# A change to a kernel

A Trainium2 kernel in raw Bass. Each change is traced through the code before it is run; then its result is given, and at the end why.

## The inputs

From the reference program:

~~~python
D_MODEL = 1024
BATCH = 1
SEQ = 128
DEPTH = 2
DEC_BATCH = 1
DEC_SEQ = 512
PAST_LEN = 128
GRID_W = 64
N_HEADS = 8
N_KV = 2
HEAD_DIM = 64
GQA = N_HEADS // N_KV
WINDOW = 128
BLOCK = 128
ATT_SCALE = HEAD_DIM ** -0.5
ROPE_BASE = 10000.0
ROPE_PAIRS = HEAD_DIM // 4
DN_HEADS = 4
DK = 128
DV = 128
DN_CONV = 5
CHUNK = 64
N_DIR = 2
ATT_Q = N_HEADS * HEAD_DIM
ATT_KV = N_KV * HEAD_DIM
DN_QK = DN_HEADS * DK
DN_V = DN_HEADS * DV
DN_CONV_CH = 2 * DN_QK + DN_V
MIX_WIDTH = ATT_Q + DN_V
IN_DIM = ATT_Q + 2 * ATT_KV + DN_CONV_CH + DN_V + 2 * N_DIR * DN_HEADS
SPLIT_POINTS = (ATT_Q, ATT_Q + ATT_KV, ATT_Q + 2 * ATT_KV, ATT_Q + 2 * ATT_KV + DN_CONV_CH,
                ATT_Q + 2 * ATT_KV + DN_CONV_CH + DN_V,
                ATT_Q + 2 * ATT_KV + DN_CONV_CH + DN_V + N_DIR * DN_HEADS)
N_EXPERTS = 16
N_GROUPS = 4
EXPERTS_PER_GROUP = N_EXPERTS // N_GROUPS
TOP_K = 2
D_FF = 512
EPS = 1e-6
kernel_name = "hybrid_swa_gdn_grouped_moe_diffusion_step"
~~~

## The kernel

This version passes the check below. Parts that the changes do not touch are left out, as marked.

~~~python
from contextlib import ExitStack
import concourse.bass as bass
from concourse import mybir
import math
import numpy as np
ALU = mybir.AluOpType
ACT = mybir.ActivationFunctionType
AX = mybir.AxisListType
F32 = mybir.dt.float32
I32 = mybir.dt.int32
F32R = mybir.dt.float32r
P = 128
D = 1024
KD = D // P
# ... lines 15 to 19 left out
NH, NKV, HD = 8, 2, 64
GQA = NH // NKV
NDIR, DH, DK = 2, 4, 128
# ... lines 23 to 25 left out
ATT_Q, ATT_KV = NH * HD, NKV * HD
# ... lines 27 to 32 left out
FF = 512
KF = FF // P
# ... lines 35 to 40 left out
PIECES, PIECE = 6, 2048
# ... lines 42 to 78 left out
    at, cols, out = 0, {}, []
# ... lines 80 to 93 left out
class Phase:
# ... lines 95 to 98 left out
    def sem(self, name):
        s = self.ctx.enter_context(self.nc.semaphore(f"{self.name}_{name}_{self.l}"))
        self.sems.append(s)
        return s
# ... lines 103 to 114 left out
        self.eng, self.sem, self.n = eng, sem, 0
# ... lines 116 to 119 left out
def col(ap, n=P):
# ... lines 121 to 128 left out
        self.G, self.A, self.bank = G, A, bank
# ... lines 130 to 168 left out
def setup_phase(nc, A, G):
    with ExitStack() as ctx:
        ph = Phase(nc, ctx, "setup")
# ... lines 172 to 174 left out
        first = FirstRows(ph, G, A, 2)
# ... lines 176 to 224 left out
                dve.tensor_copy(G.beforeb[:, :], G.c("before"))
# ... lines 226 to 235 left out
def x_stats(ph, G, l, act, junk, ready):
    sq, lns = ph.sem("x_sq_done"), ph.sem("x_ln_done")
# ... lines 238 to 246 left out
class Adaln:
    def __init__(self, ph, G, A, l, which, hi_of, lo_of, rows, junk):
        self.ph, self.G, self.A, self.l, self.which, self.hi_of, self.lo_of = ph, G, A, l, which, hi_of, lo_of
# ... lines 250 to 252 left out
        self.scaled, self.h_ready = ph.sem("h_scaled"), ph.sem("h_ready")
        self.turned, self.act_took, self.dve_took = ph.sem("h_turned"), ph.sem("act_took"), ph.sem("dve_took")
    def act_take(self, act, t):
        for half in range(2):
            act.wait_ge(self.turned, 2 * t + half + 1)
            act.activation(self.hi_of(t, half), self.turned_half(t, half), ACT.Copy).then_inc(self.act_took, 1)
    def turned_half(self, t, half):
        return self.G.ps[:, 2 * (t % 2) + half, :].rearrange("p (k n) -> p k n", k=4)
    def dve_rows(self, dve, t):
        G, c, b = self.G, int(t > 0), t % self.nrow
        if t == 0:
            dve.wait_ge(G.mod_in, 32 * (self.l + 1))
        if t >= self.nrow:
            dve.wait_ge(self.turned, 2 * (t - self.nrow) + 2)
# ... lines 267 to 270 left out
    def dve_take(self, dve, t):
        for half in range(2):
            dve.wait_ge(self.act_took, 2 * t + half + 1)
            dve.tensor_tensor(self.lo_of(t, half), self.turned_half(t, half), self.hi_of(t, half).bitcast(F32),
                              ALU.subtract).then_inc(self.dve_took, 1)
    def pe_tile(self, pe, t):
# ... lines 277 to 279 left out
        for half in range(2):
            for k in range(4):
                at = (4 * half + k) * P
                tr = pe.transpose(self.G.ps[:, 2 * (t % 2) + half, k * P:(k + 1) * P],
                                  self.rows[:, t % self.nrow, at:at + P], self.G.c("ident"))
            tr.then_inc(self.turned, 1)
class Joined:
    def __init__(self, ph, G, A, l, R, place):
        self.G, self.A, self.l, self.R, self.place = G, A, l, R, place
        self.got = [ph.dma_sem(G.soft[f"y_got{t}"]) for t in range(NT)]
        self.first, self.both, self.gated, self.added = (ph.sem(n) for n in ("y_first", "y_both", "y_gated", "x_added"))
        self.sq, self.lns, self.rstd_ready = (ph.sem(n) for n in ("x_sq_done", "x_ln_done", "x_rstd_ready"))
# ... lines 292 to 299 left out
    def act_first(self, act, t):
        a = self.place(t, 0)
        act.wait_ge(self.got[t], 32)
        act.activation(a, a, ACT.Copy, scale=self.R.gates[:, 0, t:t + 1]).then_inc(self.first, 1)
# ... lines 304 to 311 left out
    def dve_sum(self, dve, t):
        G, a, b = self.G, self.place(t, 0), self.place(t, 1)
        if t == 0:
            dve.wait_ge(G.gate_in, 16 * self.l)
        dve.wait_ge(self.first, t + 1)
# ... lines 317 to 322 left out
def projection_phase(nc, l, A, G, M, before):
    QKH = NH + NKV
    NQK = 2 * DH
    with ExitStack() as ctx:
        ph = Phase(nc, ctx, "projection", l)
# ... lines 328 to 337 left out
        RS, RC = 2, 2
        at = [0]
# ... lines 340 to 349 left out
        xa, lo, hi, nb, lnb = (ph.sb(n, [P, NT, NDIR * DH]) for n in ("xa", "lo", "hi", "nb", "lnb"))
# ... lines 351 to 375 left out
        loaded = [ph.sem(f"in_loaded{i}") for i in range(RS)]
# ... lines 377 to 379 left out
        s_ = {n: ph.sem(n) for n in names}
# ... lines 381 to 384 left out
        def take_turn(op, eng, n, sem, **kw):
            eng.wait_ge(s_["turn_p"], n + 1)
            bank = G.ps[:, 4 + n % 4, :]
# ... lines 388 to 391 left out
            ins.then_inc(s_[sem], 1)
# ... lines 393 to 411 left out
        def low_block(dve, n):
            dve.wait_ge(s_["w_hi"], n + 1)
            dve.tensor_tensor(raw_block(n, ring_r), raw_block(n), high_block(n).bitcast(F32), ALU.subtract).then_inc(s_["w_lo"], 1)
        with nc.Block() as block:
# ... lines 416 to 450 left out
            def _(pe):
                def rows(g, tiles, between=None):
                    r0 = {QG: 0, KVG: NT, ZG: 2 * NT}[g]
                    for t in tiles:
                        r = r0 + t
                        if t == 0:
                            pe.wait_ge(s_["w_lo"], {QG: QB, KVG: CB0, ZG: len(blocks)}[g])
# ... lines 458 to 460 left out
                        for k in range(KD):
                            if k == KD // 2 and between is not None:
                                ada.pe_tile(pe, between)
                            hi, lo = h_hi[:, k, t * P:(t + 1) * P], h_low(k, t, t + 1)[:, 0, :]
                            w_hi, w_lo = high_of(g)[:, k, 0:n], ring_r[:, g % RS, k, 0:n]
# ... lines 466 to 469 left out
                def q_turn(n):
# ... lines 471 to 475 left out
                    bank = G.ps[:, 4 + n % 4, :]
                    if n < NT:
                        for k in range(GQA):
                            tr = pe.transpose(bank[:, k * P:(k + 1) * P], G.qkv[:, n, 2 * k * HD:2 * (k + 1) * HD], G.c("ident"))
                    else:
                        u = n - NT
                        tr = pe.transpose(bank[:, 0:P], kctx[:, :] if u == NT else G.qkv[:, u, ATT_Q:ATT_Q + ATT_KV], G.c("ident"))
                    tr.then_inc(s_["turn_p"], 1)
# ... lines 484 to 491 left out
                for ct in range(CT):
                    g = C0G + ct // 4
                    pe.wait_ge(s_["w_lo"], CB0 + ct + 1)
                    if ct >= 2:
                        pe.wait_ge(s_["chan_taken"], 2 * (ct - 1))
                    w_hi, w_lo = high_block(CB0 + ct), raw_block(CB0 + ct, ring_r)
# ... lines 498 to 527 left out
                for which, sem, taken in ((2, "vt_p", "v_taken"), (1, "kt_p", "k_taken")):
                    for t in range(NT):
# ... lines 530 to 533 left out
                        for h in range(DH):
                            tr = pe.transpose(G.ps[:, 2 * (which - 1) + t % 2, h * P:(h + 1) * P],
                                              G.qkvT[:, which * DH + h, tok0(t):tok0(t) + P], G.c("ident"))
                        tr.then_inc(s_[sem], 1)
            @block.scalar
            def _(act):
                def take_row(r):
# ... lines 541 to 549 left out
                    act.activation(dst, src, ACT.Copy).then_inc(s_["row_taken"], 1)
# ... lines 551 to 565 left out
                def high(n):
# ... lines 567 to 572 left out
                    act.activation(high_block(n), raw_block(n), ACT.Copy).then_inc(s_["w_hi"], 1)
# ... lines 574 to 611 left out
                for ct in range(CT):
# ... lines 613 to 617 left out
                    act.activation(raw[:, ct % RC, 2 + LAT:2 + LAT + P], G.ps[:, b, P:2 * P], ACT.Copy).then_inc(s_["chan_taken"], 1)
# ... lines 619 to 621 left out
                    act.activation(cvs[:, ct % RC, :], raw[:, ct % RC, 0:OUTL], ACT.Copy, scale=cwT[:, ct:ct + 1]).then_inc(s_["tap0"], 1)
# ... lines 623 to 636 left out
                act.activation(lo[:, :, :], lo[:, :, :], ACT.Exp).then_inc(s_["e1"], 1)
# ... lines 638 to 640 left out
                act.activation(lo[:, :, :], lo[:, :, :], ACT.Ln, bias=1.0).then_inc(s_["l1"], 1)
# ... lines 642 to 653 left out
                for t in range(NT):
                    act.wait_ge(s_["vt_p"], t + 1)
                    act.activation(M.vrow[:, t, :], G.ps[:, 2 + t % 2, :], ACT.Copy).then_inc(s_["v_taken"], 1)
            @block.vector
            def _(dve):
# ... lines 659 to 756 left out
                dve.tensor_tensor(lo[:, :, :], lo[:, :, :], hi[:, :, :], ALU.subtract).then_inc(s_["x_ready"], 1)
# ... lines 758 to 776 left out
                dve.tensor_tensor(M.dec[:, :, :, :], M.gtot[:, :, :, :], M.cum[:, :, :, :], ALU.subtract).then_inc(s_["gc_read"], 1)
# ... lines 778 to 786 left out
class Units:
    STRIP, N = 32, 128
    NU = 6 * D // 512
    def __init__(self, ph, G, A, l):
        self.G, self.A, self.l = G, A, l
# ... lines 792 to 795 left out
        at = (KD - NT) * 512
# ... lines 797 to 800 left out
        self.cleared, self.small_in, self.loaded, self.done, self.ready = (
            ph.sem(n) for n in ("ada_cleared", "ada_small_in", "ada_in", "ada_done", "mod_ready"))
        self.out = [ph.sem(f"mod_out{i}") for i in range(2)]
        self.out_in = ph.sem("out_weights_in")
    def bank(self, j=None):
# ... lines 806 to 827 left out
    def all_transfers(self, sp):
        for i in range(len(self.todo)):
            if i:
                sp.wait_ge(self.done, i)
# ... lines 832 to 841 left out
    def load_out_weights(self, sp):
        w = self.A.w_out[self.l]
        sp.wait_ge(self.done, len(self.todo))
        for k in range(ATT_Q // P):
            for h in range(2):
                for kv in range(NKV):
                    first = (kv * GQA + k) * HD
                    sp.dma_start(self.out_weights(k, h)[kv * HD:(kv + 1) * HD, :],
                                 w[first:first + HD, h * 512:(h + 1) * 512]).then_inc(self.out_in, 16)
# ... lines 851 to 853 left out
    def products(self, pe, n):
# ... lines 855 to 864 left out
        at, rows = l * self.NU + u, DEPTH * self.NU
# ... lines 866 to 868 left out
        mm.then_inc(self.done, 1)
    def take(self, dve, n):
        i = self.of_pair(n)
        if i is None:
            return
        if i >= 2:
            dve.wait_ge(self.out[i % 2], 32 * (i // 2))
        dve.wait_ge(self.done, i + 1)
        if self.todo[i] in self.scales:
            dve.scalar_tensor_tensor(out=self.rows[:, i % 2, :], in0=self.bank(), scalar=1.0, in1=self.gains[:, self.scales.index(self.todo[i]), :],
                                     op0=ALU.add, op1=ALU.mult).then_inc(self.ready, 1)
        else:
            dve.tensor_copy(self.rows[:, i % 2, :], self.bank()).then_inc(self.ready, 1)
def mixer_phase(nc, l, A, G, M):
# ... lines 883 to 886 left out
    with ExitStack() as ctx:
        ph = Phase(nc, ctx, "mixer", l)
# ... lines 889 to 908 left out
        s_ = {n: ph.sem(n) for n in names}
# ... lines 910 to 927 left out
        bank = lambda b: G.ps[:, b, :].rearrange("p (h n) -> p h n", h=DH)
        blocks = lambda b, c=0: G.ps[:, b, 256 * c:256 * (c + 1)].rearrange("p (h n) -> p h n", h=DH)
        with nc.Block() as block:
# ... lines 931 to 944 left out
            def _(pool):
# ... lines 946 to 950 left out
                for s in range(NT):
# ... lines 952 to 962 left out
                    for d in range(2):
# ... lines 964 to 969 left out
                        pool.tensor_tensor(Sg[:, d], S[:, st, d], col(M.gtot[:, d, tt[d], :]), ALU.mult).then_inc(s_["sg_done"], 1)
# ... lines 971 to 977 left out
            def _(pe):
# ... lines 979 to 997 left out
                def turn(n):
                    t, j, run = pair(n)
                    pe.wait_ge(s_["norm_done"], n + 1)
                    if n:
                        pe.wait_ge(s_["out_done"], n)
                    for kv in range(NKV):
                        for i in range(len(run)):
                            tr = pe.transpose(G.ps[:, 6 + kv, i * P:(i + 1) * P], pr[:, kv, i * P:(i + 1) * P], G.c("ident"))
                    tr.then_inc(s_["pt_p"], 1)
# ... lines 1007 to 1023 left out
                def four(b, lhsT, rhs, sem):
                    for h in range(DH):
                        mm = pe.matmul(G.ps[:, b, h * P:(h + 1) * P], lhsT(h), rhs(h), start=True, stop=True)
                    mm.then_inc(s_[sem], 1)
                def eight(b, c, lhsT, rhs, sem):
# ... lines 1029 to 1032 left out
                    mm.then_inc(s_[sem], 1)
                for s in range(NT):
# ... lines 1035 to 1057 left out
                    for v in range(LV):
# ... lines 1059 to 1069 left out
                        for d in range(2):
                            pe.wait_ge(s_["t1_done"], lev(s, v, d))
                            if v:
                                pe.wait_ge(s_["y_done"], lev(s, v - 1, d, LV - 1))
# ... lines 1074 to 1117 left out
            def _(act):
# ... lines 1119 to 1126 left out
                def take(n):
                    nk = len(pair(n)[2]) * P
                    act.wait_ge(s_["pt_p"], n + 1)
                    act.activation(pT[:, :, 0:nk], G.ps[:, 6:8, 0:nk], ACT.Copy).then_inc(s_["pt_taken"], 1)
# ... lines 1131 to 1133 left out
                for s in range(NT):
# ... lines 1135 to 1143 left out
                    for d in range(2):
                        act.wait_ge(s_["x0_p"], at(s, d))
                        act.activation(flat(X[:, d]), G.ps[:, d, 0:256], ACT.Copy).then_inc(s_["x0_done"], 1)
                    for v in range(LV):
                        for d in range(2):
                            act.wait_ge(s_["t1_p"], lev(s, v, d))
                            act.activation(flat(T1[:, d]), G.ps[:, d, 0:256], ACT.Copy).then_inc(s_["t1_done"], 1)
# ... lines 1151 to 1156 left out
                    act.activation(flat(T1L[:, :, :]), G.ps[:, 2, 0:256], ACT.Copy, scale=-1.0).then_inc(s_["t1l_done"], 1)
# ... lines 1158 to 1165 left out
                    for d in range(2):
                        act.wait_ge(s_["u2_done"], at(s, d))
                        act.activation(flat(w[:, d]), G.ps[:, d, :], ACT.Copy).then_inc(s_["w_done"], 1)
# ... lines 1169 to 1172 left out
            def _(dve):
# ... lines 1174 to 1200 left out
                for s in range(NT):
                    tt, st, n0 = tiles(s), 0 if s == 0 else 1, s * PER
                    sc = lambda a, d: col(a[:, d, tt[d], :])
                    for d in range(2):
                        dve.wait_ge(s_["g_p"], at(s, d))
# ... lines 1206 to 1214 left out
                    for d in range(2):
                        dve.wait_ge(s_["kq_p"], at(s, d))
                        dve.tensor_tensor(QK[:, d], bank(2 + d), E[:, d], ALU.mult).then_inc(s_["qk_done"], 1)
                    stats(n0)
                    for v in range(LV):
                        for d in range(2):
# ... lines 1221 to 1225 left out
                            dve.tensor_tensor(X[:, d], X[:, d], blocks(d, 1), ALU.subtract).then_inc(s_["x_done"], 1)
                            dve.wait_ge(s_["yy_p"], lev(s, v, d))
                            if v:
                                dve.wait_ge(s_["y_done"], lev(s, v - 1, d, LV - 1))
                            else:
                                dve.wait_ge(s_["y0_done"], at(s, d))
                            if v < LV - 1:
                                dve.tensor_tensor(Y[:, d], Y[:, d], blocks(2 + d), ALU.subtract).then_inc(s_["y_done"], 1)
# ... lines 1234 to 1249 left out
                    for d in range(2):
                        dve.wait_ge(s_["ks_p"], at(s, d))
                        ch.link(dve.tensor_tensor(z[:, d], bank(d), sc(M.ecum, d), ALU.mult))
                        dve.tensor_tensor(z[:, d], M.vrow[:, tt[d], :].rearrange("p (h n) -> p h n", h=DH), z[:, d],
                                          ALU.subtract).then_inc(s_["z_done"], 1)
                    stats(n0 + 2)
                    for d in range(2):
                        dve.wait_ge(s_["xz_p"], at(s, d))
                        dve.tensor_tensor(u2[:, d], bank(d), sc(M.dec, d), ALU.mult).then_inc(s_["u2_done"], 1)
                    norm(n0 + 2)
                    for d in range(2):
                        dve.wait_ge(s_["ds_p"], at(s, d))
                        dve.wait_ge(s_["sg_done"], at(s, d))
                        dve.tensor_tensor(S[:, st, d], Sg[:, d], bank(2 + d), ALU.add).then_inc(s_["st_done"], 1)
# ... lines 1264 to 1275 left out
def tail_phase(nc, l, A, G, M, R):
    with ExitStack() as ctx:
        ph = Phase(nc, ctx, "tail", l)
        KA = ATT_Q // P
        NR = 2 * NT
        BM, BL, BO, NOB, BX = 0, 1, 2, 3, 6
        wo, gate, tmp, gain = (G.carve(a, s) for a, s in ((KA * D, (KD - KA, D)), (KD * D, (2, D)), ((KD + 2) * D, (2, 512)), ((KD + 3) * D, (DK,))))
# ... lines 1283 to 1286 left out
        def pool_of(buffer):
            flat, at = buffer, [0]
            def take(*shape):
                at[0] += math.prod(shape)
                view = flat[:, at[0] - math.prod(shape):at[0]]
                if len(shape) == 1:
                    return view
                names = "abcd"[:len(shape)]
                return view.rearrange(f"p ({' '.join(names)}) -> p {' '.join(names)}", **dict(zip(names, shape)))
# ... lines 1296 to 1322 left out
        names = ("wd_in gain_in gate_in mrow_in row2_in rt_in raw_in h_out0 h_out1 h_out2 chain sq_done ss_done ln_done rs_done z_done mix_ready turned "
                 "m_took out_p mul_done x_done xt_p x_took x_sq ms_done lnx rstd_done scaled h_ready mrow_p mcol_done rwc_done "
                 "brow_p brow_done logit_p lg_done sig_done sel_ready cnt_p pos_p nch_done base_p hot_done idx_p idx_ready").split()
        s_ = {n: ph.sem(n) for n in names}
        with nc.Block() as block:
            @block.sync
            def _(sp):
# ... lines 1330 to 1340 left out
                sp.dma_start(gate, A.mod_rows[l][:, 2 * D:3 * D].partition_broadcast(P)).then_inc(s_["gate_in"], 16)
# ... lines 1342 to 1345 left out
                for j in range(2, PIECES):
# ... lines 1347 to 1351 left out
                sp.wait_ge(s_["raw_in"], 16 * PIECES)
            @block.gpsimd
            def _(pool):
                pool.wait_ge(s_["turned"], NT)
# ... lines 1356 to 1358 left out
                pool.indirect_dma_start(out=R.xg, out_offset=None, in_=A.h_table,
                                        in_offset=bass.IndirectOffsetOnAxis(ap=R.idx[:, 0:1], axis=0)).then_inc(G.soft["gathered"], 16)
            @block.tensor
            def _(pe):
                def part(r, first):
                    t, h = r // 2, r % 2
                    for k in range(KA) if first else range(KA, KD):
                        src = M.aT[:, k, :] if first else mT[:, k - KA, :]
                        w = M.out_weights(k, h) if first else wo[:, k - KA, h * 512:(h + 1) * 512]
# ... lines 1368 to 1370 left out
                def turn(t):
                    pe.wait_ge(s_["mix_ready"], t + 1)
                    if t:
                        pe.wait_ge(s_["m_took"], t)
                    for k in range(DH):
                        tr = pe.transpose(G.ps[:, BM, k * P:(k + 1) * P], M.o[:, t, k * P:(k + 1) * P], G.c("ident"))
                    tr.then_inc(s_["turned"], 1)
                def x_turn(r):
# ... lines 1379 to 1382 left out
                    for k in range(4):
                        at = (4 * h + k) * P
                        tr = pe.transpose(G.ps[:, BX + r % 2, k * P:(k + 1) * P], G.x[:, t, at:at + P], G.c("ident"))
                    tr.then_inc(s_["xt_p"], 1)
# ... lines 1387 to 1398 left out
                turn(0)
# ... lines 1400 to 1407 left out
                for r in range(NR):
# ... lines 1409 to 1414 left out
                    if r % 2 == 0 and r // 2 + 1 < NT:
                        turn(r // 2 + 1)
# ... lines 1417 to 1445 left out
            def _(act):
                def take_m(t):
                    act.wait_ge(s_["turned"], t + 1)
                    act.activation(mT[:, :, t * P:(t + 1) * P], G.ps[:, BM, :].rearrange("p (k n) -> p k n", k=DH),
                                   ACT.Copy).then_inc(s_["m_took"], 1)
                def take_x(r):
                    t, h = r // 2, r % 2
                    act.wait_ge(s_["xt_p"], r + 1)
                    act.activation(hT[h][:, :, t * P:(t + 1) * P], G.ps[:, BX + r % 2, :].rearrange("p (k n) -> p k n", k=4),
                                   ACT.Copy).then_inc(s_["x_took"], 1)
# ... lines 1456 to 1466 left out
                for r in range(NR):
# ... lines 1468 to 1482 left out
                    elif t:
                        store(t - 1)
                act.activation(warm[:, 1:2], G.eps[:, :], ACT.Sigmoid)
                last = (NT - 1) % 3
                act.wait_ge(s_["scaled"], NT)
                act.wait_ge(s_["rstd_done"], NT)
                act.activation(rows[:, last, :], rows[:, last, :], ACT.Copy, scale=rstd[:, NT - 1:NT]).then_inc(s_["scaled"], 1)
# ... lines 1490 to 1495 left out
            def _(dve):
                ch = Chain(dve, s_["chain"])
                def gated(t):
                    o = M.o[:, t, :].rearrange("p (h n) -> p h n", h=DH)
                    ch.link(dve.tensor_tensor(o, o, col(rs[:, t, :]), ALU.mult))
                    ch.link(dve.tensor_tensor(o, o, row(gain, DH), ALU.mult))
                    dve.tensor_tensor(M.o[:, t, :], M.o[:, t, :], G.z[:, t, :], ALU.mult).then_inc(s_["mix_ready"], 1)
                def add(r):
                    t, h = r // 2, r % 2
                    dve.wait_ge(s_["out_p"], r + 1)
                    dve.tensor_tensor(tmp[:, r % 2, :], G.ps[:, BO + r % NOB, :], gate[:, int(t > 0), h * 512:(h + 1) * 512],
# ... lines 1507 to 1539 left out
                for c in range(2):
                    ins = dve.tensor_tensor(rwc[:, c], rw[:, :, :], col(mcol[:, (2 + c) * KD:(3 + c) * KD], NE), ALU.mult)
# ... lines 1542 to 1551 left out
                for r in range(NR):
# ... lines 1553 to 1556 left out
                    elif t + 2 < NT:
# ... lines 1558 to 1562 left out
                last = NT - 1
                dve.wait_ge(s_[f"h_out{last % 3}"], 16)
                dve.tensor_tensor(rows[:, last % 3, :], G.x[:, last, :], scale[:, 1, :], ALU.mult).then_inc(s_["scaled"], 1)
                dve.wait_ge(s_["xt_p"], NR)
                dve.tensor_copy(hT[1][:, :, last * P:T], G.ps[:, BX + 1, :].rearrange("p (k n) -> p k n", k=4)).then_inc(s_["x_took"], 1)
                dve.wait_ge(s_["logit_p"], NT - 1)
                dve.wait_ge(s_["rstd_done"], NT - 1)
                ch.link(dve.tensor_tensor(lg[:, 0:last, :], G.ps[:, BL, 0:last * NE].rearrange("p (t e) -> p t e", e=NE),
                                          col(rstd[:, 0:last], NE), ALU.mult))
                dve.tensor_tensor(lg[:, 0:last, :], lg[:, 0:last, :], brow[:, 0:last, :], ALU.add).then_inc(s_["lg_done"], 1)
                dve.wait_ge(s_["logit_p"], NT)
                dve.wait_ge(s_["rstd_done"], NT)
                dve.scalar_tensor_tensor(out=lg[:, last, :], in0=G.ps[:, BM, 0:NE], scalar=rstd[:, last:NT], in1=brow[:, last, :],
# ... lines 1576 to 1584 left out
                dve.tensor_tensor(by4(sel), rank[:, :, :], col(gsel[:, :, :].rearrange("p t g -> p (t g)"), EPG),
                                  ALU.mult).then_inc(s_["sel_ready"], 1)
                dve.wait_ge(s_["scaled"], NT + 1)
                dve.tensor_tensor(rows[:, last % 3, :], rows[:, last % 3, :], shift[:, 1, :], ALU.add).then_inc(s_["h_ready"], 1)
# ... lines 1589 to 1599 left out
                ch.link(dve.tensor_tensor(sAB[:, 0, :], sum2[:, :], sAB[:, 1, :], ALU.subtract))
                ch.link(dve.tensor_tensor(ge[:, :, :], col(pairs(sAB), MAXC + 1), row(G.c("bounds"), 2 * NT), ALU.is_ge))
                dve.tensor_reduce(cidx[:, :], ge[:, :, 1:], AX.X, ALU.add)
                ch.link(dve.tensor_tensor(onec[:, :, :], ge[:, :, 0:MAXC], ge[:, :, 1:], ALU.subtract))
                ch.link(dve.scalar_tensor_tensor(out=pp[:, :], in0=cidx[:, :], scalar=-float(P), in1=pairs(sAB), op0=ALU.mult, op1=ALU.add))
                dve.tensor_tensor(onep, row(G.c("places"), 2 * NT), col(pp[:, :], P), ALU.is_equal)
# ... lines 1606 to 1612 left out
                dve.tensor_scalar(R.last[:, :], G.ps[:, BX + 1, 33:33 + NE], -1.0, None, ALU.add)
                dve.tensor_tensor(tmp2[:, 0, :], base[:, 1:], base[:, 0:NE], ALU.subtract)
# ... lines 1615 to 1620 left out
                for n in range(2):
                    ch.link(dve.tensor_tensor(bi[:, :, :], slot[:, :, :], col(sAB[:, n, :], NE), ALU.is_equal))
                    ch.link(dve.tensor_tensor(bi[:, :, :], bi[:, :, :], sc[:, :, :], ALU.mult))
                    ch.link(dve.tensor_reduce(R.gates[:, n, :], bi[:, :, :], AX.X, ALU.add))
                ch.link(dve.tensor_tensor(den[:, :], R.gates[:, 0, :], R.gates[:, 1, :], ALU.add))
                ch.link(dve.reciprocal(den[:, :], den[:, :]))
                for n in range(2):
                    ch.link(dve.tensor_tensor(R.gates[:, n, :], R.gates[:, n, :], den[:, :], ALU.mult))
        ph.close()
def expert_phase(nc, l, A, G, R):
    with ExitStack() as ctx:
        ph = Phase(nc, ctx, "expert", l)
        raw = R.raw
        w_hi = ph.sb("w_hi", [P, PIECES, PIECE], F32R)
        w_lo = ph.sb("w_lo", [P, PIECES, PIECE], F32R)
        xg = R.xg
        h_hi = ph.sb("hid_hi", [P, KF * P], F32R)
        ph.sb("unused", [P, XG_GAP])
        ph.sb("place_of_xg", [P, D])
        ph.sb("unused2", [P, X_GAP])
        x_hi, x_lo = (ph.sb(n, [P, KD * P], F32R) for n in ("x_hi", "x_lo"))
        h_lo = ph.sb("hid_lo", [P, KF * P], F32R)
        sg = ph.sb("sg", [P, FF])
        hid = ph.sb("hid", [P, FF])
        y = ph.sb("y", [P, D])
# ... lines 1646 to 1660 stand in the diff
            def expert(e, final):
                n = eng.value_load(R.chunks[0:1, bass.ds(e, 1)], min_val=1, max_val=NT)
                base = eng.value_load(R.base[0:1, bass.ds(e, 1)], min_val=0, max_val=MAXC - 1)
                with eng.If(n > 1):
                    with eng.Fori(0, NT - 1) as c:
                        with eng.If(n > c + 1):
                            chunk(e, nc.s_assert_within(base + c, 0, MAXC - 1), False, final)
                chunk(e, eng.value_load(R.last[0:1, bass.ds(e, 1)], min_val=0, max_val=MAXC - 1), True, final)
            with eng.Fori(0, NE - 1) as e:
                expert(e, False)
            expert(NE - 1, True)
        with nc.Block() as block:
            @block.sync
            def _(sp):
                with sp.Fori(0, NE - 1) as e:
                    for j in range(PIECES):
                        sp.wait_ge(w_lo_done, e * PIECES + (j + 1))
                        sp.dma_start(raw[:, j, :], piece_of(A, l, e + 1, j)).then_inc(raw_in[j], 16)
                if l + 1 < DEPTH:
                    sp.wait_ge(w_lo_done, (NE - 1) * PIECES + 4)
                    load_first(sp, A, G, l + 1, True, True)
                sp.wait_ge(w_lo_done, (NE - 1) * PIECES + 5)
                sp.dma_start(G.gate_view, A.mod_rows[l][:, 5 * D:6 * D].partition_broadcast(P)).then_inc(G.gate_in, 16)
            @block.gpsimd
            def _(pool):
                def gather_next(k):
                    pool.wait_ge(xt_p, k + 2)
                    pool.sem_inc(passed, 1)
                    pool.tensor_copy(cur[:, :], R.idx[:, bass.ds(k + 1, 1)]).then_inc(picked, 1)
                    pool.wait_ge(picked, k + 1)
                    pool.sem_inc(passed, 1)
                    pool.indirect_dma_start(out=xg[:, :], out_offset=None, in_=A.h_table,
                                            in_offset=bass.IndirectOffsetOnAxis(ap=cur[:, 0:1], axis=0)).then_inc(gathered, 16)
                for_experts(pool, lambda e, k, last, final: gather_next(k))
                total = pool.value_load(R.base[0:1, NE:NE + 1], min_val=1, max_val=MAXC)
                pool.wait_ge(gathered, total * 16 + 16)
# ... lines 1697 to 1743 stand in the diff
                            pe.wait_ge(w_lo_done, e * PIECES + (j + 1))
                        if q % HQ == 0:
                            pe.wait_ge(h_hi_done, k * 2 + (q // HQ + 1))
                        for h in range(2):
                            w = slice(q % 2 * D + h * 512, q % 2 * D + (h + 1) * 512)
                            pe.matmul(G.ps[:, 5 + h, :], h_hi[:, at], w_hi[:, j, w], start=(q == 0), stop=False)
                            pe.matmul(G.ps[:, 5 + h, :], h_hi[:, at], w_lo[:, j, w], start=False, stop=False)
                        if q % HQ == 0:
                            pe.wait_ge(h_lo_done, k * 2 + (q // HQ + 1))
# ... lines 1753 to 1808 stand in the diff
                total = act.value_load(R.base[0:1, NE:NE + 1], min_val=1, max_val=MAXC)
                act.wait_ge(y_out, total * 16 + 16)
# ... lines 1811 to 1826 stand in the diff
                    def next_lo(j):
# ... lines 1828 to 1850 stand in the diff
def combine_phase(nc, l, A, G, R):
    with ExitStack() as ctx:
        ph = Phase(nc, ctx, "combine", l)
        yy = ph.sb("yy", [P, NT, 2, D])
        gate = G.gate_view
        got = [ph.dma_sem(G.soft[f"y_got{t}"]) for t in range(NT)]
        first, both, gated, added, x_out = (ph.sem(n) for n in ("first", "both", "gated", "added", "x_out"))
        with nc.Block() as block:
            @block.sync
            def _(sp):
                for t in range(NT):
                    dst = A.y_prompt[0] if t == 0 else A.y_sample[0][(t - 1) * P:t * P, :]
                    sp.wait_ge(added, t + 1)
                    sp.dma_start(dst, G.x[:, t, :]).then_inc(x_out, 16)
                sp.wait_ge(x_out, 16 * NT)
            @block.gpsimd
            def _(pool):
                for t in range(NT):
                    for n in range(2):
                        pool.indirect_dma_start(out=yy[:, t, n, :], out_offset=None, in_=A.y_table,
                                                in_offset=bass.IndirectOffsetOnAxis(ap=R.slots[:, n, t:t + 1], axis=0))\
                            .then_inc(got[t], 16)
# ... lines 1873 to 1875 left out
            def _(act):
                for t in range(NT):
                    act.wait_ge(got[t], 32)
                    act.activation(yy[:, t, 0, :], yy[:, t, 0, :], ACT.Copy, scale=R.gates[:, 0, t:t + 1]).then_inc(first, 1)
            @block.vector
            def _(dve):
                dve.wait_ge(G.gate_in, 16 * (l + 1))
                for t in range(NT):
                    a, b = yy[:, t, 0, :], yy[:, t, 1, :]
                    dve.wait_ge(first, t + 1)
# ... lines 1886 to 1888 left out
                    dve.tensor_tensor(b, b, gate[:, int(t > 0), :], ALU.mult).then_inc(gated, 1)
# ... lines 1890 to 1894 left out
def build(nc, A, const_cols, n_const, layers=DEPTH):
    with ExitStack() as top:
        def sb(name, shape, dt=F32, ctx=top):
            return ctx.enter_context(nc.sbuf_tensor(name, shape, dt))
        G = Names()
        G.ps = top.enter_context(nc.psum_tensor("ps", [P, 8, 512], F32))
        G.const = sb("consts_sb", [P, n_const])
        G.c = lambda name: G.const[:, const_cols[name][0]:const_cols[name][1]]
        G.x = sb("x_sb", [P, NT, D])
        G.eps, G.lnq = sb("eps", [P, 1]), sb("lnq", [P, 1])
        G.zero = sb("zero", [P, ZERO])
        G.eyeb, G.maskb = sb("eye_bf", [P, P], BF16), sb("mask_bf", [P, 2, P], BF16)
        G.onesb, G.beforeb = sb("ones_bf", [P, P], BF16), sb("before_bf", [P, P], BF16)
# ... lines 1908 to 1910 left out
        G.raw_r = rounded("shared_r", [P, PIECES * PIECE])
        G.raw = sb("shared", [P, PIECES * PIECE])
# ... lines 1913 to 1918 left out
        G.carve = carve
        G.first_view = carve(0, (KD, 512))
        G.mod_view = [carve(KD * 512 + n * 2 * D, (2, D)) for n in range(2)]
        G.gate_view = carve(4 * PIECE, (2, D))
        G.rstd = sb("rstd", [P, layers, NT])
        G.q_in, G.mod_in, G.gate_in = (top.enter_context(nc.semaphore(n)) for n in ("first_weights_in", "first_rows_in", "gate_rows_in"))
        G.y_zero = top.enter_context(nc.semaphore("y_zero"))
        G.condT = sb("condT", [P, KD, FirstRows.STRIP])
        G.const_cols = const_cols
        G.soft = {n: top.enter_context(nc.semaphore(n)) for n in
                  ["gathered"] + [f"y_got{t}" for t in range(NT)]}
# ... lines 1930 to 1936 left out
        for l, R in enumerate(choices):
            with ExitStack() as moe:
                R.chunks = sb(f"chunks_{l}", [P, NE], I32, ctx=moe)
                R.base = sb(f"chunk_base_{l}", [P, NE + 1], I32, ctx=moe)
                R.last = sb(f"last_chunk_{l}", [P, NE], I32, ctx=moe)
                R.idx = sb(f"slot_tokens_{l}", [P, MAXC + 1], I32, ctx=moe)
                R.raw = G.carve(0, (PIECES, PIECE))
# ... lines 1944 to 1994 left out
~~~

## The check

Each version is built for the chip and then run in the instruction-level simulator with its race detector on. The run must end, and the outputs must be finite and agree with the reference within bounds. A version can fail by a data race, a semaphore race, a deadlock, NaN or inf, wrong values, a read of memory that it has not written, or a refusal by the build. The simulator fills memory that was never written with NaN and refuses most reads of bytes that still belong to an earlier tile.

## Change 1, to the kernel above

~~~diff
--- before.py
+++ after.py
@@ -1646,15 +1646,17 @@
         cur = ph.sb("cur_idx", [P, 1], I32)
         warm = ph.sb("warm", [P, 1])
         raw_in = [ph.sem(f"raw_in{j}") for j in range(PIECES)]
-        picked, g_p, u_p, xt_p, ht_p, y_p, half_used, w_hi_done, w_lo_done = (
-            ph.sem(n) for n in "picked g_p u_p xt_p ht_p y_p half_used w_hi_done w_lo_done".split())
-        sg_done, hid_done, x_hi_done, x_lo_done, h_hi_done, h_lo_done, ya, yd, y_out, passed = (
-            ph.sem(n) for n in "sg_done hid_done x_hi_done x_lo_done h_hi_done h_lo_done ya yd y_out passed".split())
+        picked, g_half, g_p, u_half, u_p, xt_p, ht_p, d_half, y_p, w_hi_done, w_lo_done = (
+            ph.sem(n) for n in "picked g_half g_p u_half u_p xt_p ht_p d_half y_p w_hi_done w_lo_done".split())
+        sg_done, hid_done, x_hi_done, x_lo_done, h_hi_done, h_lo_done, y_done, y_out, passed = (
+            ph.sem(n) for n in "sg_done hid_done x_hi_done x_lo_done h_hi_done h_lo_done y_done y_out passed".split())
         gathered = ph.dma_sem(G.soft["gathered"])
         turned = G.ps[:, 2:4, :].rearrange("p b n -> p (b n)")
         HQ = KF // 2
         def half_of(a, m):
             return a.rearrange("p (n q) -> p n q", q=KF)[:, :, m * HQ:(m + 1) * HQ]
+        def x_half(m):
+            return slice(m * KD // 2 * P, (m + 1) * KD // 2 * P)
         def hid_turned(m):
             return G.ps[:, 4 + 3 * m, 0:HQ * P]
         def for_experts(eng, chunk):
@@ -1697,47 +1699,59 @@
                 pool.sem_inc(passed, 1)
             @block.tensor
             def _(pe):
-                def turn(k, first, until):
-                    if first == 0:
-                        pe.wait_ge(gathered, k * 16 + 16)
-                    for n in range(first, until):
+                def turn(k):
+                    pe.wait_ge(gathered, k * 16 + 16)
+                    for n in range(KD):
                         tr = pe.transpose(turned[:, n * P:(n + 1) * P], xg[:, n:D:KD], G.c("ident"))
-                    if until == KD:
-                        tr.then_inc(xt_p, 1)
+                    tr.then_inc(xt_p, 1)
                 def hid_turn(k, m):
                     pe.wait_ge(hid_done, k * 2 + (m + 2))
                     for n in range(HQ):
                         q = m * HQ + n
                         tr = pe.transpose(hid_turned(m)[:, n * P:(n + 1) * P], hid[:, q:FF:KF], G.c("ident"))
                     tr.then_inc(ht_p, 1)
-                def product(bank, hi, lo, j, col, first, last):
-                    w = slice(col, col + 512)
-                    pe.matmul(bank, hi, w_hi[:, j, w], start=first, stop=False)
-                    pe.matmul(bank, hi, w_lo[:, j, w], start=False, stop=False)
-                    return pe.matmul(bank, lo, w_hi[:, j, w], start=False, stop=last)
+                def product(bank, q, j):
+                    w, at = slice(q % 4 * FF, q % 4 * FF + 512), slice(q * P, (q + 1) * P)
+                    pe.matmul(bank, x_hi[:, at], w_hi[:, j, w], start=(q == 0), stop=False)
+                    pe.matmul(bank, x_hi[:, at], w_lo[:, j, w], start=False, stop=False)
+                    return pe.matmul(bank, x_lo[:, at], w_hi[:, j, w], start=False, stop=(q == KD - 1))
+                def gate(q):
+                    return product(G.ps[:, 0, :], q, q // 4)
+                def up(q):
+                    return product(G.ps[:, 1, :], q, 2 + q // 4)
+                def gate_head(e, k, between):
+                    pe.wait_ge(x_lo_done, k * 2 + 1)
+                    pe.wait_ge(w_lo_done, e * PIECES + 1)
+                    for q in range(4):
+                        mm = gate(q)
+                        if q in between:
+                            between[q]()
+                    mm.then_inc(g_half, 1)
                 for s in (u_p, xt_p, ht_p, y_p):
                     pe.sem_inc(s, 1)
-                turn(0, 0, KD)
+                turn(0)
+                gate_head(0, 0, {})
                 def chunk(e, k, last, final):
-                    pe.wait_ge(x_lo_done, k + 1)
+                    pe.wait_ge(x_lo_done, k * 2 + 2)
+                    pe.wait_ge(w_lo_done, e * PIECES + 2)
+                    for q in range(4, KD):
+                        mm = gate(q)
+                    mm.then_inc(g_p, 1)
+                    turn(k + 1)
                     pe.wait_ge(hid_done, k * 2 + 1)
-                    for n, done in ((0, g_p), (1, u_p)):
-                        for q in range(KD):
-                            j = 2 * n + q // 4
-                            if q % 4 == 0:
-                                pe.wait_ge(w_lo_done, e * PIECES + (j + 1))
-                            at = slice(q * P, (q + 1) * P)
-                            mm = product(G.ps[:, n, :], x_hi[:, at], x_lo[:, at], j, q % 4 * FF, q == 0, q == KD - 1)
-                            if last and q == 3:
-                                mm.then_inc(half_used, 1)
-                        mm.then_inc(done, 1)
-                    turn(k + 1, 0, 4)
-                    hid_turn(k, 0)
-                    turn(k + 1, 4, 6)
-                    hid_turn(k, 1)
-                    turn(k + 1, 6, KD)
-                    pe.wait_ge(ya, k + 1)
-                    pe.wait_ge(yd, k + 1)
+                    for q in range(KD):
+                        if q % 4 == 0:
+                            pe.wait_ge(w_lo_done, e * PIECES + (3 + q // 4))
+                        mm = up(q)
+                        if q % 4 == 3:
+                            mm.then_inc((u_half, u_p)[q // 4], 1)
+                    if final:
+                        hid_turn(k, 0)
+                        hid_turn(k, 1)
+                    else:
+                        pe.wait_ge(sg_done, k + 1)
+                        gate_head(e + 1 if last else e, k + 1, {1: lambda: hid_turn(k, 0), 2: lambda: hid_turn(k, 1)})
+                    pe.wait_ge(y_done, k + 1)
                     for q in range(KF):
                         j, at = 4 + q // 2, slice(q * P, (q + 1) * P)
                         if q % 2 == 0:
@@ -1753,56 +1767,54 @@
                         for h in range(2):
                             w = slice(q % 2 * D + h * 512, q % 2 * D + (h + 1) * 512)
                             mm = pe.matmul(G.ps[:, 5 + h, :], h_lo[:, at], w_hi[:, j, w], start=False, stop=(q == KF - 1))
-                            if q == KF - 1:
-                                mm.then_inc(y_p, 1)
-                        if last and q == 1:
-                            mm.then_inc(half_used, 1)
+                        if q % 2:
+                            mm.then_inc((d_half, y_p)[q // 2], 1)
                 for_experts(pe, chunk)
             @block.scalar
             def _(act):
-                def take(k):
-                    act.wait_ge(xt_p, k + 2)
-                    act.wait_ge(u_p, k + 1)
-                    act.activation(x_hi[:, :], turned, ACT.Copy).then_inc(x_hi_done, 1)
+                def take(m):
+                    act.activation(x_hi[:, x_half(m)], turned[:, x_half(m)], ACT.Copy).then_inc(x_hi_done, 1)
                 def split(j):
                     act.activation(w_hi[:, j, :], raw[:, j, :], ACT.Copy).then_inc(w_hi_done, 1)
-                act.sem_inc(ya, 1)
+                act.sem_inc(y_done, 1)
                 act.sem_inc(y_out, 16)
                 split(0)
                 act.wait_ge(xt_p, 2)
-                act.activation(x_hi[:, :], turned, ACT.Copy).then_inc(x_hi_done, 1)
+                for m in range(2):
+                    take(m)
                 for j in range(1, PIECES):
                     split(j)
                 def chunk(e, k, last, final):
                     def next_hi(j):
                         if last and not final:
                             act.wait_ge(raw_in[j], e * 16 + 16)
-                            if j % 2 == 0:
-                                act.wait_ge(half_used, e * 3 + (j // 2 + 1))
-                            elif j < 5:
-                                act.wait_ge((g_p, u_p)[j // 2], k + (1 + j // 2))
-                            else:
-                                act.wait_ge(y_p, k * 2 + 3)
+                            act.wait_ge((g_half, g_p, u_half, u_p, d_half, y_p)[j], k + (1, 1, 1, 2, 1, 2)[j])
                             split(j)
                     act.activation(warm[:, :], G.eps[:, :], ACT.Silu)
+                    next_hi(0)
                     act.wait_ge(g_p, k + 1)
                     act.wait_ge(hid_done, k * 2 + 1)
                     act.activation(sg[:, :], G.ps[:, 0, :], ACT.Silu).then_inc(sg_done, 1)
-                    for j in range(3):
-                        next_hi(j)
-                    act.wait_ge(y_p, k * 2 + 1)
+                    next_hi(1)
+                    if not final:
+                        act.wait_ge(xt_p, k + 3)
+                        act.wait_ge(u_half, k + 1)
+                        take(0)
+                    next_hi(2)
+                    if not final:
+                        act.wait_ge(u_p, k + 2)
+                        take(1)
+                    act.wait_ge(y_p, k + 1)
                     for m in range(2):
                         act.wait_ge(ht_p, k * 2 + (m + 2))
                         act.activation(h_hi[:, m * HQ * P:(m + 1) * HQ * P], hid_turned(m), ACT.Copy).then_inc(h_hi_done, 1)
-                    take(k + 1)
                     next_hi(3)
                     next_hi(4)
-                    act.wait_ge(y_p, k * 2 + 3)
+                    act.wait_ge(y_p, k + 2)
                     act.wait_ge(y_out, k * 16 + 16)
-                    act.activation(y[:, 0:512], G.ps[:, 5, :], ACT.Copy).then_inc(ya, 1)
+                    act.activation(y[:, :], G.ps[:, 5:7, :].rearrange("p b n -> p (b n)"), ACT.Copy).then_inc(y_done, 1)
                     next_hi(5)
-                    act.wait_ge(ya, k + 2)
-                    act.wait_ge(yd, k + 2)
+                    act.wait_ge(y_done, k + 2)
                     dst = A.y_table.rearrange("(c p) n -> c p n", p=P)[bass.ds(k, 1)].rearrange("a p n -> p (a n)")
                     act.dma_start(dst, y[:, :]).then_inc(y_out, 16)
                 for_experts(act, chunk)
@@ -1811,16 +1823,17 @@
                 act.sem_inc(passed, 1)
             @block.vector
             def _(dve):
-                def take(k):
-                    dve.wait_ge(x_hi_done, k + 1)
-                    dve.tensor_tensor(x_lo[:, :], turned, x_hi[:, :].bitcast(F32), ALU.subtract).then_inc(x_lo_done, 1)
+                def take(k, m):
+                    dve.wait_ge(x_hi_done, k * 2 + (m + 1))
+                    dve.tensor_tensor(x_lo[:, x_half(m)], turned[:, x_half(m)], x_hi[:, x_half(m)].bitcast(F32),
+                                      ALU.subtract).then_inc(x_lo_done, 1)
                 def split(e, j):
                     dve.wait_ge(w_hi_done, e * PIECES + (j + 1))
                     dve.tensor_tensor(w_lo[:, j, :], raw[:, j, :], w_hi[:, j, :].bitcast(F32), ALU.subtract).then_inc(w_lo_done, 1)
-                for s in (hid_done, yd):
-                    dve.sem_inc(s, 1)
+                dve.sem_inc(hid_done, 1)
                 split(0, 0)
-                take(0)
+                for m in range(2):
+                    take(0, m)
                 for j in range(1, PIECES):
                     split(0, j)
                 def chunk(e, k, last, final):
@@ -1828,23 +1841,21 @@
                         if last and not final:
                             split(e + 1, j)
                     next_lo(0)
+                    if not final:
+                        take(k + 1, 0)
                     dve.wait_ge(sg_done, k + 1)
                     dve.wait_ge(u_p, k + 2)
                     dve.wait_ge(ht_p, k * 2 + 1)
                     for m in range(2):
                         dve.tensor_tensor(half_of(hid[:, :], m), half_of(sg[:, :], m), half_of(G.ps[:, 1, :], m),
                                           ALU.mult).then_inc(hid_done, 1)
+                    if not final:
+                        take(k + 1, 1)
                     for m in range(2):
                         at = slice(m * HQ * P, (m + 1) * HQ * P)
                         dve.wait_ge(h_hi_done, k * 2 + (m + 1))
                         dve.tensor_tensor(h_lo[:, at], hid_turned(m), h_hi[:, at].bitcast(F32), ALU.subtract).then_inc(h_lo_done, 1)
-                    take(k + 1)
-                    for j in range(1, 3):
-                        next_lo(j)
-                    dve.wait_ge(y_p, k * 2 + 3)
-                    dve.wait_ge(y_out, k * 16 + 16)
-                    dve.tensor_copy(y[:, 512:1024], G.ps[:, 6, :]).then_inc(yd, 1)
-                    for j in range(3, PIECES):
+                    for j in range(1, PIECES):
                         next_lo(j)
                 for_experts(dve, chunk)
         ph.close()
~~~

### Trace

**Step 1. Inventory, in diff order.**
- Semaphores: `half_used`, `ya`, `yd` go; `g_half`, `u_half`, `d_half`, `y_done` come. `x_half(m)` is columns 512m to 512m+512.
- PE: `turn(k)` is whole. Gate pieces q=0..3 of the next chunk (bank 0) move ahead of the down product (banks 5, 6), with hid transposes (banks 4, 7) between them.
- PE down: `d_half` after q=1, `y_p` after q=3.
- ACT: `take` in halves (bank 2, bank 3), new waits in `next_hi`, y copied from banks 5:7 in one instruction.
- DVE: `take` in halves, the y copy removed, `take` and the h hand-off skipped or moved under `if not final`.

**Step 2. Start-up values.** PE adds 1 to `u_p`, `xt_p`, `ht_p`, `y_p`; DVE adds 1 to `hid_done`; ACT adds 1 to `y_done` and 16 to `y_out`. `turn(0)` makes `xt_p` 2, which ACT awaits. Two takes give `x_hi_done` 2 and `x_lo_done` 2. `gate_head(0, 0)` needs `x_lo_done` 1 and `w_lo_done` 1, both reachable. `g_half` becomes 1.

**Step 3. Chunk 0, x operands.** PE waits `x_lo_done` 2, runs gate 4..7, and `g_p` becomes 1. Does `turn(1)` overwrite banks 2, 3 too early? `x_lo_done` 2 follows both reads of each half. The gather for it comes from `gather_next(0)`, which waits `xt_p` 2, already met. `xt_p` becomes 3 and ACT waits `k + 3` = 3. ACT `take(0)` overwrites x_hi half 0: its readers on PE are gate 0..3 and up 0..3, and `u_half` 1 comes after up(3). Half 1 waits `u_p` 2, after up(7). DVE follows `x_hi_done` 3 and 4, so x_lo is covered through it.

**Step 4. Bank 0 and bank 1.** Can `gate_head` of chunk 1 overwrite bank 0 before Silu reads it? `pe.wait_ge(sg_done, k + 1)` stands before it. Up of chunk 1 writes bank 1 after `hid_done` 3, that is, both multiplies of chunk 0. The group in bank 0 stays open over hid transposes and down products, but these use banks 4, 7, 5 and 6. The Trainium skill's PSUM page confines a `first_mm` clear to the bank written, so the partial sum survives.

**Step 5. hid and h.** `hid_turn(0, 0)` waits `hid_done` 2, `hid_turn(0, 1)` waits 3. Both lie in PE order after the previous down product, which waited for `h_lo_done`, so banks 4 and 7 are free. ACT writes h_hi after `y_p` `k + 1`: at k=0 the initial 1, at k=1 the 2 from down of chunk 0. The DVE rewrite of hid waits `ht_p` `k * 2 + 1`. No overlap found.

**Step 6. y.** Down k waits `y_done` `k + 1`: 1 at chunk 0, 2 at chunk 1, which is the copy of chunk 0. ACT waits `y_p` 2 and the old DMA through `y_out` 16, copies 1024 columns (the old x copy spanned two banks and 1024 columns the same way, within ScalarE's 4K PSUM free size), then waits `y_done` 2 before the DMA. The removed DVE `y_out` wait went with its only write.

**Step 7. Weights.** For k a last chunk, index j: 0 waits `g_half` k+1, 1 `g_p` k+1, 2 `u_half` k+1, 3 `u_p` k+2, 4 `d_half` k+1, 5 `y_p` k+2. Each is the end of the last reader of that piece for expert e. Does `gate_head(e + 1, ...)` read new pieces? It waits `w_lo_done` (e+1)*6+1, made by `next_lo(0)`, after `next_hi(0)`. At e=0, that is 7. SP reloads raw[0] after `w_lo_done` 1. No cycle there.

**Step 8. Circular waits, middle trip.** PE in `gate_head(k+1)` needs DVE `take(k+1, 0)`, which needs ACT `take(0)`, which needs `u_half` k+1 and `xt_p` k+3, both earlier in PE's order. ACT `next_hi(2)` stands between the halves but waits only for raw_in[2] and `u_half`. DVE `take(k+1, 1)` needs ACT `take(1)`, before h_hi in ACT's order. The DVE multiply needs `sg_done`, `u_p` and the old `ht_p`. The order is acyclic.

**Step 9. Meaning of `final`.** Is `final` true only for the very last chunk? `for_experts` calls `chunk(e, nc.s_assert_within(base + c, 0, MAXC - 1), False, final)` inside `if n > c + 1`, and `expert(NE - 1, True)` passes True. So the non-last chunks of expert 15 carry `final=True, last=False`. Before the change only `last and not final` was tested, which is false either way. Now `if final:` on PE skips `gate_head(e, k + 1)`, and `if not final:` skips both takes.

**Step 10. Numbers for that path.** Say expert 15 has two chunks, k=20 and k=21. In chunk 20 nothing raises `x_hi_done` past 42 or `x_lo_done` past 42. In chunk 21 PE waits `x_lo_done` 21*2+2 = 44 for ever; ACT waits `g_p` 22 for ever. That is a certain hang once `n > 1` for expert 15 in either layer.

**Step 11. Is the path taken?** With 640 tokens (128 + 512) and TOP_K 2, there are 1280 assignments over 16 experts, 80 on average against 128 rows per chunk. A balanced expert 15 has one chunk and the body is skipped at run time. The router's inputs are not printed. The gate rows and shift common to the sample tokens may skew the load, yet a single given expert must exceed 128. The printed lines do not decide this.

**Step 12. Last chunk of expert 15.** `turn(k+1)` runs with the surplus gather, as earlier; nothing reads banks 2, 3 after. `hid_turn` runs without a gate head. `d_half` and `y_p` rise, ACT copies y, and PE leaves no wait open. `load_first` waits `w_lo_done` 94 and the gate rows wait 95; DVE's order of splits is unchanged in count. The semaphore total grows by one in the phase.

**Step 13. Weighing.** The one fault found is a conditional hang, when expert 15 needs a second chunk. With a mean of 80 per expert it probably stays within one. The riskiest new access is otherwise the early gate group in bank 0, closed by `pe.wait_ge(sg_done, k + 1)`. The forecast is a pass, with deadlock the clear alternative.

Verdict before the run: it passes the check (chance of passing: 62 in 100).

### Result

The version deadlocked.

~~~text
DeadlockException: Deadlock detected!
simulate(): machine quiescent with 5 timeline(s) still parked — deadlock:
  The program has branches, so an instruction said to be still to come may never run.
  Core 0: PE is stuck at I-16323 (EventSemaphore, just before kernel.py:1715): expert_x_lo_done_1 (Sem237) is 34 and must be >= 36. Everything found on this core that adds to it has run; DVE I-16872 (TensorTensor, kernel.py:1828) is the last in program order.
  Core 0: SP is stuck at I-17000 (EventSemaphore, just after kernel.py:1685): barrier_Pool_Activation_PE_DVE_SP_release (Sem97) is 0 and must be >= 1. PL I-17003 (EventSemaphore, just before kernel.py:111) would add 4, but comes 1 instruction after I-17002, where PL is stuck; 3 more instructions would add to it.
  Core 0: PL is stuck at I-17002 (EventSemaphore, just before kernel.py:111): barrier_Pool_Activation_PE_DVE_SP_gather (Sem96) is 1 and must be >= 4. ACT I-16993 (Drain) would add 1, but comes 17 instructions after I-17296, where ACT is stuck; 14 more instructions would add to it.
  Core 0: DVE is stuck at I-16973 (RegisterAlu, just before kernel.py:1850): expert_sg_done_1 (Sem234) is 17 and must be >= 18. ACT I-16692 (Activation, kernel.py:1797) would add 1, but comes 1 instruction after I-17296, where ACT is stuck.
  Core 0: ACT is stuck at I-17296 (FusedRegOps, just before kernel.py:1797): expert_g_p_1 (Sem225) is 17 and must be >= 18. PE I-16335 (Matmult, kernel.py:1717) would add 1, but comes 12 instructions after I-16323, where PE is stuck.
~~~

## Trying a fix

Steps 9 and 10 found this fault. Here k is 17: PE needs `x_lo_done` 36 against 34, and ACT needs `g_p` 18 against 17. Expert 15's first chunk was therefore 16. A repair must make `final` false for non-last chunks; their one call serves PE, ACT and DVE alike.

~~~diff
--- before.py
+++ after.py
@@ -1667,5 +1667,5 @@
                     with eng.Fori(0, NT - 1) as c:
                         with eng.If(n > c + 1):
-                            chunk(e, nc.s_assert_within(base + c, 0, MAXC - 1), False, final)
+                            chunk(e, nc.s_assert_within(base + c, 0, MAXC - 1), False, False)
                 chunk(e, eng.value_load(R.last[0:1, bass.ds(e, 1)], min_val=0, max_val=MAXC - 1), True, final)
             with eng.Fori(0, NE - 1) as e:
~~~

Chunk 16 now runs both takes, raising `x_lo_done` to 36, and `gate_head(15, 17, ...)`, so `g_p` can reach 18. `next_hi` and `next_lo` still skip, because `last` is false. Experts 0 to 14 used 16 chunks, so this middle path already ran in layer 1. The remaining risk lies in the last chunk and the later phases of layer 1, which the hang hid, or in values compared only at the end. A pass is likely. Chance of passing: 90 in 100.

The patched version passed the check.

The pass confirms the cause; the patch cures the fault and gives up nothing of the change, since the non-last chunks of expert 15 now also run the gate pieces and takes for the chunk that follows. It was not run on a chip. "A repair must make `final` false for non-last chunks" is too strong: the tests under `final` could also have asked for `last`. No further place needs mending.

## Why change 1 failed

The deciding rule comes from the code: a step that prepares the next chunk may be skipped only when no chunk follows. Before the change, ACT and DVE tested `final` only as `last and not final`, PE did not test it, and `turn` and `take` ran for every chunk, so the value passed to non-last chunks did no harm. A chip would hang too: by the code, no instruction on this path adds the missing increments.

The trace in hindsight. Steps 9 and 10 reached the defect and the stuck wait correctly. The error is in step 13. Step 11 gave the mean, "80 on average against 128 rows per chunk", and rightly said that the printed lines do not decide the load; step 13 still turned the mean into "it probably stays within one" and a forecast of a pass. Nothing printed bounds a single expert's load by its mean. The inner `Fori` with `n > c + 1` and `max_val=NT` is printed and allows several chunks, and step 11 itself named the shared gate and shift rows as a source of skew. The run shows expert 15 needing at least two chunks in layer 1, and one additional chunk among the fifteen experts before it.

Step 8 called the order acyclic from a trip with `final` false only. It should have been repeated with `final=True, last=False`, where no take exists to satisfy the next wait. Step 1 wrongly counts DVE's h hand-off among what is skipped or moved under `if not final`: the `h_lo` subtraction stays outside it and runs for every chunk. This had no part in the hang. The start-up counts in step 2 and the layer-end waits 94 and 95 in step 12 hold, and the patched version passed with them unchanged.

To carry over. When a change guards the preparation of the next loop item by a flag, list every flag combination the driver passes and check that the skip happens only where no item follows. With data-dependent trip counts, an average load does not rule out a path that the printed loop bounds allow.
